# Transformer block with convolution, latent attention, gated feed-forward and final norm

A Trainium2 kernel in Tile, and a series of changes to it. Each change is traced through the code, then its result is given.

The kernel runs one transformer block on 1024 tokens: RMS norm, a short convolution branch, latent attention over eight heads, a gated feed-forward with convolutions, a gated embedding and a final norm. In the main products each float32 operand is split into a high and a low float32r part, and TensorE sums three products per tile in PSUM; the up projection uses seven Winograd products per unit, taken from `TERMS`. ScalarE, VectorE and GPSIMD split and normalise, ScalarE and VectorE evacuate PSUM, and `x1d`, `x2d`, `pjd` and `gud` park intermediates in DRAM. TensorE runs in code order throughout and VectorE only inside `dve_order`; elsewhere the scheduler may reorder ready work, and semaphores derived from the tile accesses order readers and writers. Python-side `defer`, `tick` and `flush` decide where delayed norm work is emitted.

## The inputs

The reference program's inputs, by name, type and shape:

~~~text
x: float32 [1, 1024, 1024]
p: float32 [1, 1, 1024, 256]
norm_mix_g: float32 [1, 1024]
w_in: float32 [1, 1024, 1952]
conv_w: float32 [1, 3, 512]
q_norm_g: float32 [1, 256]
w_uq: float32 [1, 256, 768]
kv_norm_g: float32 [1, 128]
w_ukv: float32 [1, 128, 1024]
w_o: float32 [1, 1024, 1024]
norm_ffn_g: float32 [1, 1024]
w_up: float32 [1, 1024, 5632]
ffn_conv_w: float32 [1, 3, 5632]
ffn_conv_b: float32 [1, 5632]
w_down: float32 [1, 2816, 1024]
ple_norm_g: float32 [1, 1024]
w_ple_gate: float32 [1, 1024, 1024]
w_ple_proj: float32 [1, 256, 1024]
final_norm_g: float32 [1024]
~~~

## The kernel

This version passes the check below.

~~~python
from contextlib import ExitStack
import concourse.bass as bass
import concourse.tile as tile
from concourse import mybir
from concourse._compat import with_exitstack
F32 = mybir.dt.float32
FR = mybir.dt.float32r
I32 = mybir.dt.int32
AF = mybir.ActivationFunctionType
ALU = mybir.AluOpType
AX = mybir.AxisListType
P = 128
S = 1024
D = 1024
H = 8
NC_ = D // P
NFF = 22
EPS = 1e-6
SCALE = 96.0 ** -0.5
GROUPS = [3, 3, 3, 3, 3, 3, 4]
POOLW = 256
ACTN = (0, 3, 6)
V_MIX, V_FFN, V_PLE, V_FIN, V_Q, V_KV, V_CW, V_FW, V_FB = 0, 8, 16, 24, 32, 34, 35, 47, 179
NV = 223
U_CONV, U_OC, U_OM, U_UP, U_GATE, U_PROJ = 0, 12, 16, 20, 64, 72
@with_exitstack
def tile_block(ctx, tc, xT, pT, wlat, wun, wdn, wuq, wukv, vecs, cst, out):
    nc = tc.nc
    mm = nc.tensor.matmul
    act = nc.scalar.activation
    tt = nc.vector.tensor_tensor
    ptt = nc.gpsimd.tensor_tensor
    stt = nc.vector.scalar_tensor_tensor
    ctx.enter_context(tc.manual_schedule(engines={mybir.EngineType.PE}))
    def pool(name, side, bufs=1):
        st = ExitStack()
        p = st.enter_context(tc.tile_pool(name=name, bufs=bufs, side=side, reuse_waits="tile"))
        return p, st.close
    const, const_done = pool("const", "left")
    wp, wp_done = pool("wp", "left", 2)
    tmp, tmp_done = pool("tmp", "left", 4)
    pst = ExitStack()
    ps = pst.enter_context(tc.tile_pool(name="ps", bufs=2, space=bass.MemoryType.PSUM, reuse_waits="tile"))
    ps_done = pst.close
    dram = ctx.enter_context(tc.tile_pool(name="dram", bufs=1, space=bass.MemoryType.DRAM))
    f = lambda t: t.bitcast(F32)
    HALF = [slice(0, 512), slice(512, 1024)]
    tpool = [tmp]
    def ft(dt=F32, shape=None):
        return tpool[0].tile(shape or [P, S], dt, name="tmp")
    def big():
        return ps.tile([P, S], F32, name="big")
    smallf = [lambda: ps.tile([P, 512], F32, name="small", bufs=4)]
    def small():
        return smallf[0]()
    def halves(p):
        return [p[:, s] for s in HALF]
    def pieces(acc):
        if isinstance(acc, list):
            return [(acc[i], HALF[i]) for i in range(2)]
        return [(acc, slice(0, S))]
    clock = [0.0]
    later = []
    def defer(us, fn):
        later.append((clock[0] + us, len(later), fn))
    def tick(us):
        clock[0] += us
        while True:
            due = [x for x in later if x[0] <= clock[0]]
            if not due:
                return
            x = min(due)
            later.remove(x)
            x[2]()
    def flush():
        while later:
            x = min(later)
            later.remove(x)
            x[2]()
    vec = const.tile([P, NV], F32, name="vec")
    nc.scalar.dma_start(out=vec, in_=vecs)
    ident = const.tile([P, P], F32, name="ident")
    ones = const.tile([P, 1], F32, name="ones")
    nc.vector.memset(ones, 1.0)
    onesr = const.tile([P, P], FR, name="onesr")
    nc.vector.memset(f(onesr), 1.0)
    eps = const.tile([P, 1], F32, name="eps")
    nc.vector.memset(eps, EPS)
    warm = const.tile([P, 1], F32, name="warm")
    act(out=warm, in_=eps, func=AF.Copy)
    def vc(i):
        return vec[:, i:i + 1]
    def load_raw(src, n=1024, eng=None):
        raw = wp.tile([P, n], F32, name="wraw", bufs=3)
        (eng or nc.sync).dma_start(out=raw, in_=src)
        return raw
    loeng = [nc.gpsimd]
    def load_unit(src, n=1024, to=None):
        raw = load_raw(src, n)
        wh, wl = to or (wp.tile([P, n], FR, name="whi"), wp.tile([P, n], FR, name="wlo"))
        act(out=wh, in_=raw, func=AF.Copy)
        loeng[0].tensor_tensor(out=wl, in0=raw, in1=f(wh), op=ALU.subtract)
        return wh, wl
    tiny = []
    def gemm(acc, wh, wl, xh, xl, first, last, sl=HALF, more=False):
        hv = acc if isinstance(acc, list) else halves(acc)
        for w, x, a, z in ((wh, xh, first, False), (wh, xl, False, False), (wl, xh, False, last)):
            for p, s in zip(hv, sl):
                mm(p, w, x[:, s], start=a, stop=z, skip_group_check=more)
                for fn in tiny[0:2]:
                    fn()
                del tiny[0:2]
        tick(0.00127 * sum(x.stop - x.start for x in sl))
    def blocks(acc, w, base, xh, xl, ks, n):
        for k in ks:
            c = slice((base + k) * P, (base + k) * P + P)
            gemm(acc, w[0][:, c], w[1][:, c], xh[k], xl[k], k == 0, k == n - 1)
    def unit_gemm(u, xh, xl, acc=None):
        w = load_unit(wun[u])
        acc = acc or big()
        blocks(acc, w, 0, xh, xl, range(8), 8)
        return acc
    def rsqrt(y, v, t):
        ts = nc.vector.tensor_scalar
        yi = y.bitcast(I32)
        ts(out=yi, in0=v.bitcast(I32), scalar1=1, scalar2=None, op0=ALU.logical_shift_right)
        ts(out=yi, in0=yi, scalar1=-1.0, scalar2=float(0x5F3759DF), op0=ALU.mult, op1=ALU.add)
        for _ in range(3):
            act(out=t, in_=y, func=AF.Square)
            stt(out=t, in0=t, scalar=-0.5, in1=v, op0=ALU.mult, op1=ALU.mult)
            stt(out=y, in0=t, scalar=1.5, in1=y, op0=ALU.add, op1=ALU.mult)
    def rbc(ss, dim, r, wait, then, gap=0.5, sh=None, sl=None):
        n = ss.shape[1]
        sh = sh or ft(FR)[:, 0:n]
        sl = sl or ft(FR)[:, 0:n]
        nc.vector.tensor_copy(out=sh, in_=ss)
        tt(out=sl, in0=ss, in1=f(sh), op=ALU.subtract)
        q = ft()[:, 0:n]
        parts = [slice(c, min(c + 512, n)) for c in range(0, n, 512)]
        def part(i):
            s = parts[i]
            p = small()[:, 0:s.stop - s.start]
            mm(p, onesr, sh[:, s], start=True, stop=False)
            mm(p, onesr, sl[:, s], start=False, stop=True)
            act(out=ss[:, s], in_=p, func=AF.Identity, scale=1.0 / dim, bias=eps)
            rsqrt(r[:, s], ss[:, s], q[:, s])
            if i + 1 < len(parts):
                defer(gap, lambda: part(i + 1))
            else:
                then(r)
        defer(wait, lambda: part(0))
    def keep(n):
        p = small()
        for _ in range(n):
            mm(p, onesr, hh[0][:, 0:512], start=True, stop=True)
    def rbc_last(sums, dim, then):
        n = sums[0].shape[1] // P
        p8 = small()
        for t in range(n):
            for i, ss in enumerate(sums):
                mm(p8[:, t:t + 1], ss[:, t * P:t * P + P], ones, start=i == 0, stop=i == len(sums) - 1)
        v, y, t = [const.tile([P, n], F32, name=m) for m in ("rv", "ry", "rt")]
        nc.vector.tensor_scalar(out=v, in0=p8[:, 0:n], scalar1=1.0 / dim, scalar2=EPS, op0=ALU.mult, op1=ALU.add)
        act(out=t, in_=v, func=AF.Sqrt)
        nc.vector.reciprocal(out=y, in_=t)
        stt(out=t, in0=y, scalar=-0.5, in1=y, op0=ALU.mult, op1=ALU.mult)
        tt(out=t, in0=t, in1=v, op=ALU.mult)
        stt(out=y, in0=t, scalar=1.5, in1=y, op0=ALU.add, op1=ALU.mult)
        keep(5)
        p = small()[:, 0:n * P]
        for t in range(n):
            mm(p[:, t * P:t * P + P], y[:, t:t + 1].to_broadcast([P, P]), ident, start=True, stop=True)
        then(p)
    def norm(sh, sl, dim):
        n = sh.shape[1] // P
        ys = []
        ts, vt = nc.vector.tensor_scalar, nc.vector.tensor_tensor
        p8 = []
        def first():
            p8.append(small())
            for t in range(n):
                for i, z in enumerate((sh, sl)):
                    tiny.append(lambda t=t, i=i, z=z: mm(p8[0][:, 2 * t:2 * t + 2], z[:, t * P:t * P + P], onesr[:, 0:2], start=i == 0, stop=i == 1))
        def root():
            v, y, t = [const.tile([P, 8], F32, name=m, bufs=2)[:, 0:n] for m in ("nv", "ny", "nt")]
            yh, yl = [const.tile([P, 8], FR, name=m, bufs=2)[:, 0:n] for m in ("nyh", "nyl")]
            ts(out=v, in0=p8[0][:, 0:2 * n:2], scalar1=1.0 / dim, scalar2=EPS, op0=ALU.mult, op1=ALU.add)
            yi = y.bitcast(I32)
            ts(out=yi, in0=v.bitcast(I32), scalar1=1, scalar2=None, op0=ALU.logical_shift_right)
            ts(out=yi, in0=yi, scalar1=-1.0, scalar2=float(0x5F3759DF), op0=ALU.mult, op1=ALU.add)
            for _ in range(3):
                vt(out=t, in0=y, in1=y, op=ALU.mult)
                stt(out=t, in0=t, scalar=-0.5, in1=v, op0=ALU.mult, op1=ALU.mult)
                stt(out=y, in0=t, scalar=1.5, in1=y, op0=ALU.add, op1=ALU.mult)
            nc.vector.tensor_copy(out=yh, in_=y)
            vt(out=yl, in0=y, in1=f(yh), op=ALU.subtract)
            ys.extend((yh, yl))
        rs = []
        def second():
            for t in range(n):
                if t % 4 == 0:
                    rs.append(small()[:, 0:min(4, n - t) * P])
                c = t % 4 * P
                for i, y in enumerate(ys):
                    tiny.append(lambda p=rs[-1][:, c:c + P], y=y[:, t:t + 1], i=i: mm(p, y.to_broadcast([P, P]), identr, start=i == 0, stop=i == 1))
        return first, root, second, rs
    def conv3(src, w, bias):
        t = ft()
        if bias is None:
            act(out=t, in_=src, func=AF.Copy, scale=vc(w + 1))
        else:
            act(out=t, in_=src, func=AF.Identity, scale=vc(w + 1), bias=vc(bias))
        stt(out=t[:, 1:S], in0=src[:, 0:S - 1], scalar=vc(w), in1=t[:, 1:S], op0=ALU.mult, op1=ALU.add)
        stt(out=t[:, 0:S - 1], in0=src[:, 1:S], scalar=vc(w + 2), in1=t[:, 0:S - 1], op0=ALU.mult, op1=ALU.add)
        return t
    def split(src, hi, lo, eng=None):
        nc.scalar.copy(out=hi, in_=src)
        (eng or nc.gpsimd).tensor_tensor(out=lo, in0=src, in1=f(hi), op=ALU.subtract)
    def split_gain(x, g, hi, lo):
        act(out=hi, in_=x, func=AF.Copy, scale=g)
        stt(out=lo, in0=x, scalar=g, in1=f(hi), op0=ALU.mult, op1=ALU.subtract)
    def square_acc(ss, x, first, eng=None):
        if first:
            act(out=ss, in_=x, func=AF.Square)
        else:
            q = ft()[:, 0:x.shape[1]]
            act(out=q, in_=x, func=AF.Square)
            (eng or nc.gpsimd).tensor_tensor(out=ss, in0=ss, in1=q, op=ALU.add)
    def times(out_, acc, b):
        for p, s in pieces(acc):
            tt(out=out_[:, s], in0=p, in1=b[:, s], op=ALU.mult)
    latp, lat_done = pool("latp", "left")
    hp, h_done = pool("hp", "right")
    rawp, raw_done = pool("rawp", "right")
    qh = [latp.tile([P, S], FR, name=f"qh{i}") for i in range(2)]
    ql = [latp.tile([P, S], FR, name=f"ql{i}") for i in range(2)]
    kvh = latp.tile([P, S], FR, name="kvh")
    kvl = latp.tile([P, S], FR, name="kvl")
    T = latp.tile([P, S], F32, name="ropet")
    kth = [latp.tile([P, S], FR, name=f"kth{i}") for i in range(3)]
    ktl = [latp.tile([P, S], FR, name=f"ktl{i}") for i in range(3)]
    hh = [hp.tile([P, S], FR, name=f"hh{c}") for c in range(NC_)]
    hl = [hp.tile([P, S], FR, name=f"hl{c}") for c in range(NC_)]
    ss = rawp.tile([P, S], F32, name="ss")
    pq = [big(), big()]
    pkv = [small(), small()]
    pkr = [small(), small()]
    nc.vector.memset(f(hl[7])[:, 0:512], 1.0)
    for _ in range(8):
        mm(pkr[1], onesr, hl[7][:, 0:512], start=True, stop=True)
    for c in range(NC_):
        raw = load_raw(wlat[c], 448)
        x = ft()
        if c == 0:
            for s in HALF:
                nc.sync.dma_start(out=x[:, s], in_=xT[c][:, s])
        else:
            nc.sync.dma_start(out=x, in_=xT[c])
        if c == 1:
            nc.sync.dma_start(out=ident, in_=cst[:, S:S + P])
        wh = wp.tile([P, 512], FR, name="whi")
        wl = wp.tile([P, 384], FR, name="wlo")
        nc.vector.tensor_copy(out=wh[:, 0:384], in_=raw[:, 0:384])
        nc.vector.tensor_copy(out=wh[:, 448:512], in_=raw[:, 384:448])
        if c == 0:
            for s in HALF:
                nc.vector.tensor_scalar(out=hh[c][:, s], in0=x[:, s], scalar1=vc(V_MIX), scalar2=None, op0=ALU.mult)
            for s in HALF:
                stt(out=hl[c][:, s], in0=x[:, s], scalar=vc(V_MIX), in1=f(hh[c])[:, s], op0=ALU.mult, op1=ALU.subtract)
        else:
            split_gain(x, vc(V_MIX + c), hh[c], hl[c])
        tt(out=wl, in0=raw[:, 0:384], in1=f(wh)[:, 0:384], op=ALU.subtract)
        tt(out=wh[:, 384:448], in0=raw[:, 384:448], in1=f(wh)[:, 448:512], op=ALU.subtract)
        square_acc(ss, x, c == 0, nc.vector)
        a, z = c == 0, c == NC_ - 1
        gemm(pq[0], wh[:, 0:128], wl[:, 0:128], hh[c], hl[c], a, z)
        gemm(pq[1], wh[:, 128:256], wl[:, 128:256], hh[c], hl[c], a, z)
        gemm(pkv, wh[:, 256:384], wl[:, 256:384], hh[c], hl[c], a, z)
        for h in range(2):
            mm(pkr[h], wh[:, 384:512], hh[c][:, HALF[h]], start=a, stop=False)
        for h in range(2):
            mm(pkr[h], wh[:, 384:512], hl[c][:, HALF[h]], start=False, stop=z)
        tick(0.87)
    nc.sync.dma_start(out=T, in_=cst[:, 0:S])
    rawq = [rawp.tile([P, S], F32, name=f"rawq{i}") for i in range(2)]
    rawkv = rawp.tile([P, S], F32, name="rawkv")
    rawkr = rawp.tile([P, S], F32, name="rawkr")
    nc.vector.tensor_copy(out=rawq[0], in_=pq[0])
    nc.scalar.copy(out=rawq[1], in_=pq[1])
    krt = ft()
    for h in range(2):
        s = HALF[h]
        nc.scalar.copy(out=rawkv[:, s], in_=pkv[h])
        nc.scalar.copy(out=krt[64:128, s], in_=pkr[h][0:64])
        tt(out=rawkr[64:128, s], in0=pkr[h][64:128], in1=krt[64:128, s], op=ALU.add)
    def lat_norm(rows, dim, g, his, los):
        for i, t in enumerate(rows):
            square_acc(ss, t, i == 0)
        def then(r):
            for i, t in enumerate(rows):
                stt(out=t, in0=t, scalar=vc(g + i), in1=r, op0=ALU.mult, op1=ALU.mult)
                split(t, his[i], los[i])
        r = rawp.tile([P, S], F32, name="rbc")
        defer(14.0, lambda: rbc(ss, dim, r, 10.0, then, sh=kth[1], sl=kth[2]))
    r1 = [None]
    def lat_q():
        for t in rawq:
            ptt(out=t, in0=t, in1=r1[0], op=ALU.mult)
        lat_norm(rawq, 256, V_Q, qh, ql)
    def lat_kv():
        ptt(out=rawkv, in0=rawkv, in1=r1[0], op=ALU.mult)
        lat_norm([rawkv], 128, V_KV, [kvh], [kvl])
    def k_split(b, r, c, src):
        act(out=kth[b][r, c], in_=src, func=AF.Copy, scale=SCALE)
        stt(out=ktl[b][r, c], in0=src, scalar=SCALE, in1=f(kth[b])[r, c], op0=ALU.mult, op1=ALU.subtract)
    def lat_kr():
        tt(out=rawkr[64:128], in0=rawkr[64:128], in1=r1[0][64:128], op=ALU.mult)
        tt(out=rawkr[64:128], in0=rawkr[64:128], in1=T[64:128], op=ALU.mult)
        sw = ft()
        nc.scalar.copy(out=sw[64:96], in_=rawkr[96:128])
        nc.scalar.copy(out=sw[96:128], in_=rawkr[64:96])
        tt(out=sw[64:128], in0=sw[64:128], in1=rawkr[64:128], op=ALU.add)
        k_split(0, slice(64, 128), slice(0, S), sw[64:128])
        for i in range(1, 3):
            nc.vector.tensor_copy(out=kth[i][64:128], in_=f(kth[0])[64:128])
            nc.vector.tensor_copy(out=ktl[i][64:128], in_=f(ktl[0])[64:128])
    def set_r1(r):
        r1[0] = r
        defer(10, lat_q)
        defer(42, lat_kv)
        defer(80, lat_kr)
    rbc(ss, D, hp.tile([P, S], F32, name="rbc"), 6.0, set_r1)
    ycp, yc_done = pool("ycp", "left")
    yh, yl = [], []
    for b in range(4):
        pc = unit_gemm(U_CONV + 3 * b, hh, hl)
        t0 = ft()
        times(t0, pc, r1[0])
        pg = unit_gemm(U_CONV + 3 * b + 1, hh, hl)
        ptt(out=t0, in0=t0, in1=r1[0], op=ALU.mult)
        tt(out=t0, in0=pg, in1=t0, op=ALU.mult)
        t1 = conv3(t0, V_CW + 3 * b, None)
        ptt(out=t1, in0=t1, in1=r1[0], op=ALU.mult)
        pb = unit_gemm(U_CONV + 3 * b + 2, hh, hl)
        tt(out=t1, in0=pb, in1=t1, op=ALU.mult)
        a = ycp.tile([P, S], FR, name=f"ych{b}")
        z = ycp.tile([P, S], FR, name=f"ycl{b}")
        split(t1, a, z)
        yh.append(a)
        yl.append(z)
    flush()
    raw_done()
    h_done()
    yp, y_done = pool("yp", "right")
    atp, at_done = pool("atp", "right")
    YH = [yp.tile([P, S], FR, name=f"ymh{i}") for i in range(4)]
    YL = [yp.tile([P, S], FR, name=f"yml{i}") for i in range(4)]
    V = [atp.tile([P, H, P], FR, name=f"v{k}") for k in range(8)]
    kwh = atp.tile([P, 512], FR, name="kwh")
    kwl = atp.tile([P, 512], FR, name="kwl")
    raw = load_raw(wukv)
    vwh = atp.tile([P, 512], FR, name="vwh")
    vwl = atp.tile([P, 512], FR, name="vwl")
    nc.scalar.copy(out=vwh, in_=raw[:, 512:1024])
    ptt(out=vwl, in0=raw[:, 512:1024], in1=f(vwh), op=ALU.subtract)
    nc.scalar.copy(out=kwh, in_=raw[:, 0:512])
    ptt(out=kwl, in0=raw[:, 0:512], in1=f(kwh), op=ALU.subtract)
    def v_chunk(k):
        c = slice(k * P, k * P + P)
        p = small()
        mm(p, kvh[:, c], vwh, start=True, stop=False)
        mm(p, kvh[:, c], vwl, start=False, stop=False)
        mm(p, kvl[:, c], vwh, start=False, stop=True)
        p3 = p.rearrange("p (h v) -> p h v", v=64)
        nc.scalar.copy(out=V[k][:, :, 0:64], in_=p3)
        tt(out=V[k][:, :, 64:128], in0=p3, in1=f(V[k])[:, :, 0:64], op=ALU.subtract)
        tick(0.65)
    def k_pair(h, n):
        p = small()
        c = slice(h * 64, h * 64 + P)
        gemm([p], kwh[:, c], kwl[:, c], kvh, kvl, True, True, [HALF[n]])
        for i in range(2):
            k_split((h + i) % 3, slice(0, 64), HALF[n], p[i * 64:i * 64 + 64])
    uq = [None]
    def q_head(h, n):
        if h % 2 == 0 and n == 0:
            uq[0] = load_unit(wuq[h // 2], 512)
        if n == 0:
            qT[h] = [atp.tile([P, S], FR, name=m, bufs=2) for m in ("qth", "qtl")]
        p = small()
        s = HALF[n]
        wh, wl = uq[0]
        for k in range(2):
            c = slice(k * 256 + (h % 2) * P, k * 256 + (h % 2) * P + P)
            gemm([p], wh[:, c], wl[:, c], qh[k], ql[k], k == 0, k == 1, [s])
        q = ft()[:, 0:512]
        tt(out=q, in0=p, in1=T[:, s], op=ALU.mult)
        split(q, qT[h][0][:, s], qT[h][1][:, s])
    qT = {}
    x1d = dram.tile([NC_, P, S], F32, name="x1d")
    oc = {}
    ow = {}
    def out_conv(d, ks):
        if d % 2 == 0 and ks[0] == 0:
            ow[d // 2] = load_unit(wun[U_OC + d // 2])
        if d not in oc:
            oc[d] = [small(), small()] if d == 7 else big()
        blocks(oc[d], ow[d // 2], d % 2 * 4, yh, yl, ks, 4)
        if ks[-1] == 3:
            x = ft()
            nc.sync.dma_start(out=x, in_=xT[d])
            for p, s in pieces(oc[d]):
                tt(out=x[:, s], in0=p, in1=x[:, s], op=ALU.add)
            nc.sync.dma_start(out=x1d[d], in_=x)
    NT = 8 * H
    E_ = {}
    PT = {}
    def scores(i):
        h = i // 8
        c = slice(i % 8 * P, i % 8 * P + P)
        qa, qz = qT[h]
        ka, kz = kth[h % 3], ktl[h % 3]
        p = big()
        for s in HALF:
            mm(p[:, s], qa[:, c], ka[:, s], start=True, stop=False)
        for s in HALF:
            mm(p[:, s], qa[:, c], kz[:, s], start=False, stop=False)
        for s in HALF:
            mm(p[:, s], qz[:, c], ka[:, s], start=False, stop=True)
        m = const.tile([P, 1], F32, name="mx", bufs=4)
        su = const.tile([P, 1], F32, name="sm", bufs=4)
        nc.vector.tensor_reduce(m, p, AX.X, ALU.max, negate=True)
        e = ft()
        act(out=e, in_=p, func=AF.Exp, bias=m, accum_out=su)
        nc.vector.reciprocal(out=su, in_=su)
        w = S - POOLW
        if i % 8 in ACTN:
            act(out=e[:, 0:w], in_=e[:, 0:w], func=AF.Copy, scale=su)
        else:
            nc.vector.tensor_scalar(out=e[:, 0:w], in0=e[:, 0:w], scalar1=su, scalar2=None, op0=ALU.mult)
        if POOLW:
            nc.gpsimd.tensor_scalar(out=e[:, w:S], in0=e[:, w:S], scalar1=su, scalar2=None, op0=ALU.mult)
        E_[i] = e
        tick(1.3)
    def transposes(i):
        if i % 2 == 0:
            PT[i // 2] = (ptp.tile([P, 8, 256], FR, name="pth"), ptp.tile([P, 8, 256], FR, name="ptl"))
        pth, ptl = PT[i // 2]
        e = E_.pop(i)
        qs = slice(i % 2 * P, i % 2 * P + P)
        for g in range(2):
            t = small().rearrange("p (k q) -> p k q", q=P)
            for k in range(4):
                nc.tensor.transpose(t[:, k, :], e[:, (g * 4 + k) * P:(g * 4 + k) * P + P], ident)
            ks = slice(g * 4, g * 4 + 4)
            nc.scalar.copy(out=pth[:, ks, qs], in_=t)
            tt(out=ptl[:, ks, qs], in0=t, in1=f(pth)[:, ks, qs], op=ALU.subtract)
        tick(0.87)
    def values(j):
        h = j // 4
        pth, ptl = PT.pop(j)
        o = small()[:, 0:256]
        for k in range(8):
            if k < 7:
                mm(o, V[k][:, h, :], pth[:, k, :], start=k == 0, stop=False)
            mm(o[0:64], V[k][:, h, 0:64], ptl[:, k, :], start=False, stop=False)
        mm(o, V[7][:, h, :], pth[:, 7, :], start=False, stop=True)
        b = slice(h % 2 * 64, h % 2 * 64 + 64)
        c = slice(j % 4 * 256, j % 4 * 256 + 256)
        y = yp.tile([P, 256], F32, name="yt", bufs=3)
        nc.scalar.copy(out=y[b], in_=o[64:128])
        tt(out=y[b], in0=o[0:64], in1=y[b], op=ALU.add)
        nc.gpsimd.tensor_copy(out=YH[h // 2][b, c], in_=y[b])
        ptt(out=YL[h // 2][b, c], in0=y[b], in1=f(YH[h // 2])[b, c], op=ALU.subtract)
        tick(1.75)
    out_conv(0, [0, 1, 2])
    out_conv(1, [0, 1, 2])
    for k in range(2):
        v_chunk(k)
        out_conv(k, [3])
    for d in range(2, NC_):
        if d == 7:
            scores(0)
        out_conv(d, [0, 1, 2, 3])
        if d == 7:
            scores(1)
        v_chunk(d)
        if d in (3, 4):
            k_pair(0, d - 3)
        if d in (4, 5):
            q_head(0, d - 4)
    yc_done()
    ptp, pt_done = pool("ptp", "left", 2)
    for i in range(NT):
        h = i // 8
        if i + 2 < NT:
            scores(i + 2)
        transposes(i)
        if i % 2 == 0 and i >= 2:
            values(i // 2 - 1)
        if i % 8 in (0, 1) and h % 2 == 1 and h < H - 1:
            k_pair(h + 1, i % 8)
        if i % 8 in (2, 4) and h < H - 1:
            q_head(h + 1, i % 8 // 2 - 1)
    at_done()
    pt_done()
    lat_done()
    xt, xt_done = pool("xt", "left", 9)
    sp, s_done = pool("sp", "left")
    tmpb, tmpb_done = pool("tmpb", "left", 4)
    identr = sp.tile([P, P], FR, name="identr")
    nc.scalar.copy(out=identr, in_=ident)
    x1 = [xt.tile([P, S], F32, name="xt") for c in range(NC_)]
    for d in range(NC_):
        nc.sync.dma_start(out=x1[d], in_=x1d[d])
    x2d = dram.tile([NC_, P, S], F32, name="x2d")
    accs = {}
    ws = {}
    def out_mla(d, ks):
        if d % 2 == 0 and ks[0] == 0:
            ws[d // 2] = load_unit(wun[U_OM + d // 2])
        if d not in accs:
            accs[d] = [small(), small()] if d in (2, 7) else big()
        blocks(accs[d], ws[d // 2], d % 2 * 4, YH, YL, ks, 4)
    loeng[0] = nc.vector
    out_mla(0, [0, 1, 2])
    out_mla(1, [0, 1, 2])
    values(NT // 2 - 1)
    out_mla(2, [0, 1, 2])
    ss = ft()
    ph, wj = [], []
    dve_order = ExitStack()
    for d in range(NC_):
        out_mla(d, [3] if d < 3 else [0, 1, 2, 3])
        if d < 7:
            for p, s in pieces(accs[d]):
                tt(out=x1[d][:, s], in0=p, in1=x1[d][:, s], op=ALU.add)
            square_acc(ss, x1[d], d == 0, nc.vector)
        nc.sync.dma_start(out=x2d[d], in_=x1[d]) if d < 7 else None
        if d in (3, 4):
            raw = load_raw(pT[d - 3])
            ph.append((tmpb.tile([P, S], FR, name="tmp"), tmpb.tile([P, S], FR, name="tmp")))
            split(raw, *ph[-1], nc.vector)
        if d == 5:
            wj.append(load_unit(wun[U_PROJ]))
    y_done()
    T1S, T2S = HALF
    def stationary(g, u, n, mid, mk, later):
        lo, hi = slice(0, n), slice(n, 2 * n)
        a = {}
        def put(names, src, h, z, eng):
            nc.scalar.copy(out=h, in_=src)
            eng.tensor_tensor(out=z, in0=src, in1=f(h), op=ALU.subtract)
            for i, m in enumerate(names):
                c = slice(i * n, i * n + n)
                a[m] = (h[:, c], z[:, c])
        w2 = lambda m: wp.tile([P, 2 * n], FR, name=m)
        put(["a11", "a12"], g, w2("whi"), w2("wlo"), nc.vector)
        s14, s23 = mk("s14"), mk("s23")
        tt(out=s14[:, lo], in0=u[:, lo], in1=u[:, hi], op=ALU.add)
        tt(out=s23[:, lo], in0=s14[:, lo], in1=g[:, lo], op=ALU.subtract)
        tt(out=s14[:, hi], in0=g[:, hi], in1=s23[:, lo], op=ALU.subtract)
        tt(out=s23[:, hi], in0=g[:, lo], in1=u[:, lo], op=ALU.subtract)
        put(["s1", "s4"], s14, mid(2), mid(2), nc.vector)
        def rest():
            put(["s2", "s3"], s23, mid(2), mid(2), nc.vector)
            put(["a22"], u[:, hi], mid(1), mid(1), nc.gpsimd)
        if later is None:
            rest()
        else:
            later.append(rest)
        return a
    FULL = [slice(0, 512)]
    TERMS = {1: ("a11", "b11"), 2: ("a12", "b21"), 3: ("s4", "b22"), 4: ("a22", "t4"),
             5: ("s1", "t1"), 6: ("s2", "t2"), 7: ("s3", "t3")}
    BANK = {1: 0, 2: 0, 6: 1, 7: 1, 4: 1, 5: 2, 3: 2}
    FIRST = (1, 6, 5)
    class Unit:
        def __init__(self, a, bs, read):
            self.a, self.bs, self.read, self.banks = a, bs, read, {}
        def step(self, i):
            m = BANK[i]
            if i in FIRST:
                self.banks[m] = bank()
            p = self.banks[m]
            wh, wl = self.a[TERMS[i][0]]
            n = len(self.bs)
            for k, b in enumerate(self.bs):
                c = slice(k * P, k * P + P)
                xh, xl = b[TERMS[i][1]]
                gemm([p], wh[:, c], wl[:, c], xh, xl, i in FIRST and k == 0, k == n - 1, FULL, i not in FIRST)
            self.read(i, p)
    held = [None]
    def run(unit):
        for i in (1, 6, 5, 2, 7, 3):
            unit.step(i)
            if i == 1 and held[0]:
                held[0].step(4)
        held[0] = unit
    def run_last():
        held[0].step(4)
        held[0] = None
    bxp, bx_done = pool("bx", "right")
    pjd = dram.tile([NC_, P, S], F32, name="pjd")
    gud = dram.tile([NFF, P, S], F32, name="gud")
    hf = []
    b1 = lambda: bxp.tile([P, 512], FR, name="b1", bufs=24)
    b2 = lambda: bxp.tile([P, S], FR, name="b2", bufs=8)
    bt = lambda: xt.tile([P, S], FR, name="xt")
    def up_moving(rs, then):
        sub = ALU.subtract
        bs = [{} for _ in range(4)]
        low = [None]
        def scaled(c, i):
            o = x1[c][:, HALF[i]]
            stt(out=o, in0=o, scalar=vc(V_FFN + c), in1=rs[i], op0=ALU.mult, op1=ALU.mult)
        def diff(o, p, q):
            tt(out=o, in0=p, in1=q, op=sub)
        def behind(fn):
            if low[0]:
                low[0]()
            low[0] = fn
        def put(src, h, z):
            nc.scalar.copy(out=h, in_=src)
            behind(lambda: diff(z, src, f(h)))
            return h, z
        y1 = [[x1[k][:, s] for s in HALF] for k in range(4)]
        y2 = [[x1[k + 4][:, s] for s in HALF] for k in range(4)]
        for k in range(4):
            scaled(k, 0)
            bs[k]["b11"] = put(y1[k][0], b1(), b1())
        behind(None)
        then()
        for k in range(4):
            scaled(k, 1)
            diff(y1[k][0], y1[k][1], y1[k][0])
            bs[k]["t1"] = put(y1[k][0], b1(), b1())
        for k in range(4):
            scaled(k + 4, 0)
            scaled(k + 4, 1)
            h, z = put(x1[k + 4], b2(), b2())
            for m, s in zip(("b21", "b22"), HALF):
                bs[k][m] = (h[:, s], z[:, s])
        behind(None)
        for k in range(4):
            diff(y1[k][1], y2[k][1], y1[k][1])
            bs[k]["t3"] = put(y1[k][1], b1(), b1())
            diff(y2[k][1], y2[k][1], y1[k][0])
        hz = {}
        for n, k in ((2, 0), (2, 1), (4, 0), (2, 2), (4, 1), (4, 2), (2, 3), (4, 3)):
            if n == 2:
                hz[k] = bt(), bt()
            else:
                diff(y2[k][0], y2[k][0], y2[k][1])
            s = HALF[n == 2]
            bs[k][f"t{n}"] = put(y2[k][n == 2], hz[k][0][:, s], hz[k][1][:, s])
        behind(None)
        hf.extend(bs)
    def embed_weights(j):
        wj.append(load_unit(wun[U_PROJ + 1][:, j * 512:j * 512 + 512], 512, (b1(), b1())))
    def embed(d):
        acc = [bank(), bank()]
        w, base = (wj[0], d * 256) if d < 4 else (wj[d // 2 - 1], d % 2 * 256)
        for k in range(2):
            c = slice(base + k * P, base + k * P + P)
            gemm(acc, w[0][:, c], w[1][:, c], ph[k][0], ph[k][1], k == 0, k == 1)
        t = ft()
        for p, s in pieces(acc):
            nc.scalar.copy(out=t[:, s], in_=p)
        nc.scalar.dma_start(out=pjd[d], in_=t)
    def up_unit(c, later=None):
        raws = [load_raw(wun[U_UP + 2 * c + j]) for j in range(2)]
        mid = lambda n: sp.tile([P, n * 512], FR, name=f"wm{n}", bufs=6 if n == 2 else 4)
        a = stationary(raws[0], raws[1], 512, mid, lambda m: sp.tile([P, S], F32, name=m), later)
        ag, au = tmp.tile([P, S], F32, name="tmp"), tmp.tile([P, S], F32, name="tmp")
        add = lambda o, p, q: tt(out=o, in0=p, in1=q, op=ALU.add)
        out_, half = [], []
        def read(i, p):
            g1, g2, u1, u2 = ag[:, T1S], ag[:, T2S], au[:, T1S], au[:, T2S]
            if i == 1:
                nc.scalar.copy(out=u1, in_=p)
            elif i == 5:
                add(u2, p, u1)
            elif i == 2:
                nc.scalar.copy(out=g1, in_=p)
            elif i == 7:
                add(u2, p, u2)
            elif i in (3, 6):
                add(g2, p, g2 if half else u1)
                half.append(i)
            else:
                add(u1, p, u1)
                tpool[0] = tmpb
                t = conv3(au, V_FW + 6 * c + 3, V_FB + 2 * c + 1)
                tt(out=t, in0=out_[0], in1=t, op=ALU.mult)
                nc.sync.dma_start(out=gud[c], in_=t)
            if i in (3, 6) and len(half) == 2:
                tpool[0] = tmpb
                t = conv3(ag, V_FW + 6 * c, V_FB + 2 * c)
                act(out=t, in_=t, func=AF.Silu)
                out_.append(t)
        return Unit(a, hf, read)
    pair = [up_unit(0)]
    weights1 = []
    dve_order.enter_context(tc.manual_schedule(engines={mybir.EngineType.DVE}))
    sq, sh, sl = ft(), ft(FR), xt.tile([P, S], FR, name="xt")
    for p, s in pieces(accs[7]):
        tt(out=x1[7][:, s], in0=p, in1=x1[7][:, s], op=ALU.add)
        act(out=sq[:, s], in_=x1[7][:, s], func=AF.Square)
    for s in HALF:
        tt(out=ss[:, s], in0=ss[:, s], in1=sq[:, s], op=ALU.add)
        nc.vector.tensor_copy(out=sh[:, s], in_=ss[:, s])
        tt(out=sl[:, s], in0=ss[:, s], in1=f(sh)[:, s], op=ALU.subtract)
    nc.sync.dma_start(out=x2d[7], in_=x1[7])
    ps_done()
    pb = ctx.enter_context(tc.tile_pool(name="pb", bufs=8, space=bass.MemoryType.PSUM, reuse_waits="tile"))
    def bank():
        return pb.tile([P, 512], F32, name="bk")
    smallf[0] = bank
    norm_first, norm_root, norm_second, rs = norm(sh, sl, D)
    for j in range(2):
        embed_weights(j)
    for d in range(6):
        if d == 2:
            norm_first()
        if d == 4:
            norm_second()
        embed(d)
        if d == 2:
            norm_root()
        if d == 4:
            up_moving(rs, lambda: pair.append(up_unit(1, weights1)))
    dve_order.close()
    weights1.pop()()
    for i in (1, 5, 2, 3, 6, 7, 4):
        for unit in pair:
            unit.step(i)
        if i == 1:
            embed(6)
            embed(7)
    for c in range(2, NFF):
        run(up_unit(c))
    run_last()
    tmpb_done()
    s_done()
    xt_done()
    bx_done()
    tpool[0] = tmp
    loeng[0] = nc.vector
    xp, x_done = pool("xp", "left")
    x1 = [xp.tile([P, S], F32, name=f"x{c}") for c in range(NC_)]
    gp, g_done = pool("gp", "right", 12)
    gt = lambda: gp.tile([P, S], FR, name="gu")
    hh, hl, wg = [], [], []
    def gate_unit():
        d = len(wg)
        wg.append(load_unit(wun[U_GATE + d], to=(gt(), gt()) if d < 6 else None))
    col = 0
    c0 = 0
    for g, n in enumerate(GROUPS):
        last = g == len(GROUPS) - 1
        gu = []
        for k in range(n):
            y = ft()
            nc.sync.dma_start(out=y, in_=gud[c0 + k])
            gu.append((gt(), gt()))
            split(y, *gu[-1], nc.vector)
        if g == 0:
            for d in range(NC_):
                nc.sync.dma_start(out=x1[d], in_=x2d[d])
        gh, gl = [x[0] for x in gu], [x[1] for x in gu]
        for d in range(NC_):
            if d % 2 == 0:
                w = load_unit(wdn[:, col:col + 2 * n * P], 2 * n * P)
                col += 2 * n * P
            if d == 0:
                p01 = [[bank(), bank()] for _ in range(2)]
                for i in range(2):
                    blocks(p01[i], w, i * n, gh, gl, range(2), n)
            p = p01[d] if d < 2 else [bank(), bank()]
            blocks(p, w, d % 2 * n, gh, gl, range(2 if d < 2 else 0, n), n)
            for q, s in pieces(p):
                tt(out=x1[d][:, s], in0=q, in1=x1[d][:, s], op=ALU.add)
            if last:
                hh.append(xp.tile([P, S], FR, name=f"hh{d}"))
                hl.append(xp.tile([P, S], FR, name=f"hl{d}"))
                split_gain(x1[d], vc(V_PLE + d), hh[d], hl[d])
                if d in (1, 3, 5):
                    gate_unit()
        c0 += n
    tl, tl_done = pool("tl", "left")
    r3 = [None]
    gate_pend = []
    last_sq = []
    PARTS = [(0, 512), (512, 768), (768, 1024)]
    sf = [tl.tile([P, b - a], F32, name=f"sf{i}") for i, (a, b) in enumerate(PARTS)]
    pjs = {}
    def gate_evac(i, d, pg, pj):
        a, b = PARTS[i]
        s = slice(a, b)
        gz = ft()
        g, z = gz[:, 0:b - a], gz[:, 512:512 + b - a]
        tt(out=g, in0=pg, in1=r3[0][:, s], op=ALU.mult)
        act(out=g, in_=g, func=AF.Sigmoid)
        if b == S and d == NC_ - 1:
            act(out=warm, in_=g[:, 0:1], func=AF.Sqrt)
        tt(out=z, in0=pj, in1=g, op=ALU.mult)
        tt(out=x1[d][:, s], in0=x1[d][:, s], in1=z, op=ALU.add)
        if b == S and d >= 6:
            tt(out=z, in0=x1[d][:, s], in1=x1[d][:, s], op=ALU.mult)
            last_sq.append(z)
        elif d == 0:
            act(out=sf[i], in_=x1[d][:, s], func=AF.Square)
        else:
            act(out=g, in_=x1[d][:, s], func=AF.Square)
            tt(out=sf[i], in0=sf[i], in1=g, op=ALU.add)
        if b == S and d in (0, 1, 4):
            act(out=x1[d][:, s], in_=x1[d][:, s], func=AF.Copy, scale=vc(V_FIN + d))
    def set_r3(r):
        r3[0] = r
        while gate_pend:
            gate_evac(*gate_pend.pop(0))
    def final(i):
        a, b = PARTS[i]
        def put(d, o, r):
            stt(out=o, in0=x1[d][:, a:b], scalar=vc(V_FIN + d), in1=r, op0=ALU.mult, op1=ALU.mult)
        def put_late(d, r):
            o = x1[d][:, a:b]
            put(d, o, r)
            nc.sync.dma_start(out=out[d][:, a:b], in_=o)
        def run(r):
            if b < S:
                for d in range(NC_):
                    defer((9.0 + 2.0 * d) if a == 0 else 0.8 + 1.2 * d, lambda d=d: put_late(d, r))
                return
            rs = tl.tile([P, b - a], F32, name="rf")
            nc.scalar.copy(out=rs, in_=r)
            for i, (d0, d1) in enumerate(((2, 3), (0, 5), (1, 6), (4, 7))):
                o = ft(F32, [P, 2, b - a])
                for j, d in enumerate((d0, d1)):
                    if d in (0, 1, 4):
                        ptt(out=o[:, j], in0=x1[d][:, a:b], in1=rs, op=ALU.mult)
                    else:
                        put(d, o[:, j], r)
                eng = nc.scalar if i % 2 else nc.sync
                eng.dma_start(out=out[d0:d1 + 1:d1 - d0, :, a:b].rearrange("d p t -> p d t"), in_=o)
        return run
    ss = xp.tile([P, S], F32, name="ss")
    for d in range(NC_):
        square_acc(ss, x1[d], d == 0, nc.vector)
    rbc(ss, D, xp.tile([P, S], F32, name="rbc"), 16.0, set_r3)
    for i, (a, b) in enumerate(PARTS):
        s = slice(a, b)
        ps2 = []
        for d in range(NC_):
            if d == len(wg):
                gate_unit()
            w = wg[d]
            pj = tl.tile([P, 512], F32, name="pj", bufs=4)[:, 0:b - a]
            nc.sync.dma_start(out=pj, in_=pjd[d][:, s])
            def gate(pg, w, ks):
                for k in ks:
                    c = slice(k * P, k * P + P)
                    gemm([pg], w[0][:, c], w[1][:, c], hh[k], hl[k], k == 0, k == NC_ - 1, [s])
            if i == d == 0:
                for j in range(2):
                    ps2.append(bank())
                    gate(ps2[j], wg[j], range(7))
            if i == 0 and d < 2:
                pg = ps2[d]
                gate(pg, w, [7])
            else:
                pg = bank()[:, 0:b - a]
                gate(pg, w, range(8))
            if r3[0] is None:
                gate_pend.append((i, d, pg, pj))
            else:
                gate_evac(i, d, pg, pj)
        if b < S:
            rbc(sf[i], D, tl.tile([P, b - a], F32, name=f"rf{i}"), 8.0, final(i))
        else:
            keep(9)
            rbc_last([sf[i]] + last_sq, D, final(i))
    flush()
    tl_done()
    g_done()
    x_done()
    tmp_done()
    wp_done()
    const_done()
def _constants():
    import numpy as np
    dim = 32
    pos = np.arange(S, dtype=np.float32)
    inv = (np.float32(10000.0) ** (-np.arange(0, dim, 2, dtype=np.float32) / np.float32(dim))).astype(np.float32)
    ang = pos[None, :] * inv[:, None]
    cos, sin = np.cos(ang), np.sin(ang)
    c = np.zeros((P, S + P), np.float32)
    c[0:64, 0:S] = 1.0
    c[64:80, 0:S] = cos
    c[80:96, 0:S] = cos
    c[96:112, 0:S] = -sin
    c[112:128, 0:S] = sin
    c[:, S:] = np.eye(P, dtype=np.float32)
    return c
def kernel(**inputs):
    import numpy as np
    import concourse.bacc as bacc
    from concourse.bass_utils import run_bass_kernel_spmd
    a = {k: np.asarray(v) for k, v in inputs.items()}
    cat = np.concatenate
    def chunks(w):
        return w.reshape(-1, P, w.shape[1])
    def unit(w):
        return np.ascontiguousarray(chunks(w).transpose(1, 0, 2)).reshape(P, -1)
    def units_dk(w, per):
        k, n = w.shape[0] // P, w.shape[1] // P
        t = w.reshape(k, P, n // per, per, P).transpose(2, 1, 3, 0, 4)
        return [t[i].reshape(P, -1) for i in range(n // per)]
    w_in, w_o, w_up, w_dn = a["w_in"][0], a["w_o"][0], a["w_up"][0], a["w_down"][0]
    us = []
    for b in range(4):
        for o in (0, 1024, 512):
            us.append(unit(w_in[:, o + b * P:o + b * P + P]))
    us += units_dk(w_o[0:512], 2)
    us += units_dk(w_o[512:1024], 2)
    for c in range(NFF):
        for o in (0, NFF * P):
            us.append(unit(w_up[:, o + c * P:o + c * P + P]))
    dn = []
    c0 = 0
    for n in GROUPS:
        dn += units_dk(w_dn[c0 * P:(c0 + n) * P], 2)
        c0 += n
    for d in range(NC_):
        us.append(unit(a["w_ple_gate"][0][:, d * P:d * P + P]))
    us += units_dk(a["w_ple_proj"][0], 4)
    def swap(w):
        return cat([w[..., 16:32], w[..., 0:16]], -1)
    kr = w_in[:, 1920:1952]
    wlat = cat([w_in[:, 1536:1952], swap(kr)], 1).reshape(NC_, P, 448)
    uq = a["w_uq"][0].reshape(2, P, H, 96)
    uq = cat([uq, swap(uq[..., 64:96])], -1)
    uq = uq.reshape(2, P, 4, 256).transpose(2, 1, 0, 3).reshape(4, P, 512)
    ukv = a["w_ukv"][0].reshape(P, H, 2, 64).transpose(0, 2, 1, 3).reshape(P, 1024)
    def col(v):
        return v.reshape(-1, P).T
    def convw(w):
        n = w.shape[1] // P
        return w.reshape(3, n, P).transpose(2, 1, 0)
    fw = convw(a["ffn_conv_w"][0]).reshape(P, 2, NFF, 3).transpose(0, 2, 1, 3).reshape(P, -1)
    fb = col(a["ffn_conv_b"][0]).reshape(P, 2, NFF).transpose(0, 2, 1).reshape(P, -1)
    vecs = cat([col(a["norm_mix_g"][0]), col(a["norm_ffn_g"][0]), col(a["ple_norm_g"][0]),
                col(a["final_norm_g"]), col(a["q_norm_g"][0]), col(a["kv_norm_g"][0]),
                convw(a["conv_w"][0]).reshape(P, -1), fw, fb], 1)
    arrs = {
        "xT": a["x"][0].T.reshape(NC_, P, S),
        "pT": a["p"][0, 0].T.reshape(2, P, S),
        "wlat": wlat,
        "wun": np.stack(us),
        "wdn": cat(dn, 1),
        "wuq": uq,
        "wukv": ukv,
        "vecs": vecs,
        "cst": _constants(),
    }
    nc = bacc.Bacc("TRN2", target_bir_lowering=False, num_devices=1, dynamic_dma_scratch_size=1024)
    arrays, args = {}, []
    for k, v in arrs.items():
        v = np.ascontiguousarray(v)
        assert v.dtype == np.float32
        arrays[f"in_{k}_dram"] = v
        args.append(nc.dram_tensor(f"in_{k}_dram", v.shape, F32, kind="ExternalInput").ap())
    args.append(nc.dram_tensor("out_0_dram", (NC_, P, S), F32, kind="ExternalOutput").ap())
    with tile.TileContext(nc, schedule_with_timeline_sim=True) as tc:
        tile_block(tc, *args)
    r = run_bass_kernel_spmd(nc, [arrays], core_ids=[0])
    o = r.results[0]["out_0_dram"]
    return np.ascontiguousarray(o.reshape(D, S).T).reshape(1, S, D)
~~~

## The check

Each version is built for the chip and then run in the instruction-level simulator with its race detector on. The run must end, and the outputs must be finite and agree with the reference within bounds. A version can fail by a data race (a PSUM bank conflict among them), a semaphore race, a deadlock, NaN or inf, wrong values, a read of memory that it has not written, or a refusal by the build. The simulator fills memory that was never written with NaN and refuses most reads of bytes that still belong to an earlier tile. Tile gives a tile its slot at its first write; tiles of one tag take their slots in the order in which the code first writes them, while other ready work may be reordered; a deadlock over slots is found when the kernel is built.

## Change 1, to the kernel above

~~~diff
--- before.py
+++ after.py
@@ -785,6 +785,7 @@
                 hh.append(xp.tile([P, S], FR, name=f"hh{d}"))
                 hl.append(xp.tile([P, S], FR, name=f"hl{d}"))
                 split_gain(x1[d], vc(V_PLE + d), hh[d], hl[d])
+                square_acc(ss, x1[d], d == 0, nc.vector)
                 if d in (1, 3, 5):
                     gate_unit()
         c0 += n
@@ -806,7 +807,7 @@
             act(out=warm, in_=g[:, 0:1], func=AF.Sqrt)
         tt(out=z, in0=pj, in1=g, op=ALU.mult)
         tt(out=x1[d][:, s], in0=x1[d][:, s], in1=z, op=ALU.add)
-        if b == S and d >= 6:
+        if b == S and d == NC_ - 1:
             tt(out=z, in0=x1[d][:, s], in1=x1[d][:, s], op=ALU.mult)
             last_sq.append(z)
         elif d == 0:
@@ -831,7 +832,7 @@
         def run(r):
             if b < S:
                 for d in range(NC_):
-                    defer((9.0 + 2.0 * d) if a == 0 else 0.8 + 1.2 * d, lambda d=d: put_late(d, r))
+                    defer(9.0 + 2.0 * d, lambda d=d: put_late(d, r))
                 return
             rs = tl.tile([P, b - a], F32, name="rf")
             nc.scalar.copy(out=rs, in_=r)
~~~

The change adds `square_acc(ss, x1[d], d == 0, nc.vector)` to the last down-projection group, narrows the `last_sq` branch to the final chunk, and gives both early parts the same `put_late` delays. Two things are to be checked: whether the tile that `ss` names in that group has a `tmp` slot compatible with `ag` and `au` of both paired units, and whether `sf[2]` plus `last_sq` covers all eight squares once.

In the last group `ss` still names the tile of `ss = ft()`, one of four `tmp` slots, now live until chunk 7. Three slots remain for the pair. First writes run `au` of unit 0, `au` of unit 1, two `embed` tiles freed by their stores, `ag` of unit 0, `ag` of unit 1. The last waits for `ag` of unit 0, which `conv3(ag, ...)` finishes after that unit's step 6. On TensorE that step precedes unit 1's step 6, the pair holds at most six of eight banks, and `conv3` writes to `tmpb`. Nothing in this chain needs `ag` of unit 1, so no circle forms. Later units need two `au` and one `ag` at once, which is three.

For the last part, `sf[2]` takes chunk 0's square, chunks 1 to 6 reach the `else` branch, and chunk 7 alone enters `last_sq`. `rbc_last` sums two operands, so eight squares count once. `rbc` itself reads the `xp` tile filled afterwards. Late `put_late` calls are issued by `flush()`, before `tl_done()`.

Verdict: it passes the check.

Result: the version passed the check.

## Change 2, to the kernel above

~~~diff
--- before.py
+++ after.py
@@ -182,6 +182,8 @@
                 for i, z in enumerate((sh, sl)):
                     tiny.append(lambda t=t, i=i, z=z: mm(p8[0][:, 2 * t:2 * t + 2], z[:, t * P:t * P + P], onesr[:, 0:2], start=i == 0, stop=i == 1))
         def root():
+            while tiny:
+                tiny.pop(0)()
             v, y, t = [const.tile([P, 8], F32, name=m, bufs=2)[:, 0:n] for m in ("nv", "ny", "nt")]
             yh, yl = [const.tile([P, 8], FR, name=m, bufs=2)[:, 0:n] for m in ("nyh", "nyl")]
             ts(out=v, in0=p8[0][:, 0:2 * n:2], scalar1=1.0 / dim, scalar2=EPS, op0=ALU.mult, op1=ALU.add)
@@ -509,6 +511,7 @@
     sp, s_done = pool("sp", "left")
     tmpb, tmpb_done = pool("tmpb", "left", 4)
     identr = sp.tile([P, P], FR, name="identr")
+    r2 = sp.tile([P, 512], F32, name="r2")
     nc.scalar.copy(out=identr, in_=ident)
     x1 = [xt.tile([P, S], F32, name="xt") for c in range(NC_)]
     for d in range(NC_):
@@ -607,19 +610,28 @@
     b1 = lambda: bxp.tile([P, 512], FR, name="b1", bufs=24)
     b2 = lambda: bxp.tile([P, S], FR, name="b2", bufs=8)
     bt = lambda: xt.tile([P, S], FR, name="xt")
+    low = [None]
+    bs = [{} for _ in range(4)]
+    def behind(fn):
+        if low[0]:
+            low[0]()
+        low[0] = fn
+    def raw_moving(name, c0, tiles):
+        for k in range(4):
+            x, g = x1[c0 + k][:, T1S], vc(V_FFN + c0 + k)
+            h, z = tiles(k)
+            act(out=h, in_=x, func=AF.Copy, scale=g)
+            behind(lambda x=x, g=g, h=h, z=z: stt(out=z, in0=x, scalar=g, in1=f(h), op0=ALU.mult, op1=ALU.subtract))
+            bs[k][name] = (h, z)
+        behind(None)
     def up_moving(rs, then):
         sub = ALU.subtract
-        bs = [{} for _ in range(4)]
-        low = [None]
+        nc.scalar.copy(out=r2, in_=rs[0])
         def scaled(c, i):
             o = x1[c][:, HALF[i]]
             stt(out=o, in0=o, scalar=vc(V_FFN + c), in1=rs[i], op0=ALU.mult, op1=ALU.mult)
         def diff(o, p, q):
             tt(out=o, in0=p, in1=q, op=sub)
-        def behind(fn):
-            if low[0]:
-                low[0]()
-            low[0] = fn
         def put(src, h, z):
             nc.scalar.copy(out=h, in_=src)
             behind(lambda: diff(z, src, f(h)))
@@ -651,6 +663,7 @@
             if n == 2:
                 hz[k] = bt(), bt()
             else:
+                scaled(k + 4, 0)
                 diff(y2[k][0], y2[k][0], y2[k][1])
             s = HALF[n == 2]
             bs[k][f"t{n}"] = put(y2[k][n == 2], hz[k][0][:, s], hz[k][1][:, s])
@@ -658,12 +671,14 @@
         hf.extend(bs)
     def embed_weights(j):
         wj.append(load_unit(wun[U_PROJ + 1][:, j * 512:j * 512 + 512], 512, (b1(), b1())))
-    def embed(d):
+    def embed(d, between=None):
         acc = [bank(), bank()]
         w, base = (wj[0], d * 256) if d < 4 else (wj[d // 2 - 1], d % 2 * 256)
         for k in range(2):
             c = slice(base + k * P, base + k * P + P)
             gemm(acc, w[0][:, c], w[1][:, c], ph[k][0], ph[k][1], k == 0, k == 1)
+            if k == 0 and between:
+                between()
         t = ft()
         for p, s in pieces(acc):
             nc.scalar.copy(out=t[:, s], in_=p)
@@ -677,12 +692,10 @@
         out_, half = [], []
         def read(i, p):
             g1, g2, u1, u2 = ag[:, T1S], ag[:, T2S], au[:, T1S], au[:, T2S]
-            if i == 1:
-                nc.scalar.copy(out=u1, in_=p)
+            if i in (1, 2):
+                tt(out=u1 if i == 1 else g1, in0=p, in1=r2, op=ALU.mult)
             elif i == 5:
                 add(u2, p, u1)
-            elif i == 2:
-                nc.scalar.copy(out=g1, in_=p)
             elif i == 7:
                 add(u2, p, u2)
             elif i in (3, 6):
@@ -718,21 +731,23 @@
         return pb.tile([P, 512], F32, name="bk")
     smallf[0] = bank
     norm_first, norm_root, norm_second, rs = norm(sh, sl, D)
+    b2s = [(b2(), b2()) for _ in range(4)]
+    raw_moving("b11", 0, lambda k: (b1(), b1()))
+    embed(0)
+    embed(1, norm_first)
+    norm_root()
     for j in range(2):
         embed_weights(j)
-    for d in range(6):
-        if d == 2:
-            norm_first()
-        if d == 4:
-            norm_second()
-        embed(d)
-        if d == 2:
-            norm_root()
-        if d == 4:
-            up_moving(rs, lambda: pair.append(up_unit(1, weights1)))
+    raw_moving("b21", 4, lambda k: [z[:, T1S] for z in b2s[k]])
+    embed(2)
+    norm_second()
+    embed(3)
+    up_moving(rs, lambda: pair.append(up_unit(1, weights1)))
     dve_order.close()
     weights1.pop()()
-    for i in (1, 5, 2, 3, 6, 7, 4):
+    embed(4)
+    embed(5)
+    for i in (1, 2, 5, 3, 6, 7, 4):
         for unit in pair:
             unit.step(i)
         if i == 1:
~~~

The change feeds `b11` and `b21` from unnormalised `x1` through `raw_moving`, multiplies by `r2` in `read`, and reorders the embeds, norm and unit steps. Two things are to be checked: whether the results of steps 1 and 2 carry the factor `rs[0]` exactly once between `bs` and `r2`, and whether `y2[k][0]` is scaled exactly once before `t4` is formed from it.

`raw_moving` stores `b11` and `b21` as `x1` times the gain, without `rs`. `up_moving` then works on the same dictionaries: after `scaled(k, 0)` it runs `bs[k]["b11"] = put(y1[k][0], b1(), b1())`, and after `scaled(k + 4, 0)` it runs `bs[k][m] = (h[:, s], z[:, s])` for `b21`. `hf.extend(bs)` hands these dictionaries to the units, and `step` looks a term up only when it issues matmuls. Steps 1 and 2 therefore stream operands that already hold `rs[0]`, and `tt(out=u1 if i == 1 else g1, in0=p, in1=r2, op=ALU.mult)` applies it again. Both results carry `rs[0]` squared, and `u1` passes the error on to `u2` and `g2`.

`y2[k][0]` is scaled in the `b21` loop, and `scaled(k + 4, 0)` stands once more before `diff(y2[k][0], y2[k][0], y2[k][1])`. The first term of `t4` gets gain and `rs[0]` twice. This second fault enters the sums at step 4, the last of seven; the first enters at step 1. The feed-forward output is finite and wrong.

Verdict: it gives wrong values.

Result: the version gave wrong values.

~~~text
output 0 (1, 1024, 1024): relative error 1.088e+00 (under 2e-2 is asked for); farthest at (0, 144, 178): -805.7442016601562 for 396.24285888671875
~~~

## Change 3, to the kernel above

~~~diff
--- before.py
+++ after.py
@@ -182,6 +182,8 @@
                 for i, z in enumerate((sh, sl)):
                     tiny.append(lambda t=t, i=i, z=z: mm(p8[0][:, 2 * t:2 * t + 2], z[:, t * P:t * P + P], onesr[:, 0:2], start=i == 0, stop=i == 1))
         def root():
+            while tiny:
+                tiny.pop(0)()
             v, y, t = [const.tile([P, 8], F32, name=m, bufs=2)[:, 0:n] for m in ("nv", "ny", "nt")]
             yh, yl = [const.tile([P, 8], FR, name=m, bufs=2)[:, 0:n] for m in ("nyh", "nyl")]
             ts(out=v, in0=p8[0][:, 0:2 * n:2], scalar1=1.0 / dim, scalar2=EPS, op0=ALU.mult, op1=ALU.add)
@@ -509,6 +511,7 @@
     sp, s_done = pool("sp", "left")
     tmpb, tmpb_done = pool("tmpb", "left", 4)
     identr = sp.tile([P, P], FR, name="identr")
+    r2 = sp.tile([P, 512], F32, name="r2")
     nc.scalar.copy(out=identr, in_=ident)
     x1 = [xt.tile([P, S], F32, name="xt") for c in range(NC_)]
     for d in range(NC_):
@@ -607,19 +610,28 @@
     b1 = lambda: bxp.tile([P, 512], FR, name="b1", bufs=24)
     b2 = lambda: bxp.tile([P, S], FR, name="b2", bufs=8)
     bt = lambda: xt.tile([P, S], FR, name="xt")
+    low = [None]
+    bs = [{} for _ in range(4)]
+    def behind(fn):
+        if low[0]:
+            low[0]()
+        low[0] = fn
+    def raw_moving(name, c0, tiles):
+        for k in range(4):
+            x, g = x1[c0 + k][:, T1S], vc(V_FFN + c0 + k)
+            h, z = tiles(k)
+            act(out=h, in_=x, func=AF.Copy, scale=g)
+            behind(lambda x=x, g=g, h=h, z=z: stt(out=z, in0=x, scalar=g, in1=f(h), op0=ALU.mult, op1=ALU.subtract))
+            bs[k][name] = (h, z)
+        behind(None)
     def up_moving(rs, then):
         sub = ALU.subtract
-        bs = [{} for _ in range(4)]
-        low = [None]
+        nc.scalar.copy(out=r2, in_=rs[0])
         def scaled(c, i):
             o = x1[c][:, HALF[i]]
             stt(out=o, in0=o, scalar=vc(V_FFN + c), in1=rs[i], op0=ALU.mult, op1=ALU.mult)
         def diff(o, p, q):
             tt(out=o, in0=p, in1=q, op=sub)
-        def behind(fn):
-            if low[0]:
-                low[0]()
-            low[0] = fn
         def put(src, h, z):
             nc.scalar.copy(out=h, in_=src)
             behind(lambda: diff(z, src, f(h)))
@@ -628,19 +640,14 @@
         y2 = [[x1[k + 4][:, s] for s in HALF] for k in range(4)]
         for k in range(4):
             scaled(k, 0)
-            bs[k]["b11"] = put(y1[k][0], b1(), b1())
+            scaled(k, 1)
+            diff(y1[k][0], y1[k][1], y1[k][0])
+            bs[k]["t1"] = put(y1[k][0], b1(), b1())
         behind(None)
         then()
         for k in range(4):
-            scaled(k, 1)
-            diff(y1[k][0], y1[k][1], y1[k][0])
-            bs[k]["t1"] = put(y1[k][0], b1(), b1())
-        for k in range(4):
-            scaled(k + 4, 0)
             scaled(k + 4, 1)
-            h, z = put(x1[k + 4], b2(), b2())
-            for m, s in zip(("b21", "b22"), HALF):
-                bs[k][m] = (h[:, s], z[:, s])
+            bs[k]["b22"] = put(y2[k][1], b2s[k][0][:, T2S], b2s[k][1][:, T2S])
         behind(None)
         for k in range(4):
             diff(y1[k][1], y2[k][1], y1[k][1])
@@ -658,12 +665,14 @@
         hf.extend(bs)
     def embed_weights(j):
         wj.append(load_unit(wun[U_PROJ + 1][:, j * 512:j * 512 + 512], 512, (b1(), b1())))
-    def embed(d):
+    def embed(d, between=None):
         acc = [bank(), bank()]
         w, base = (wj[0], d * 256) if d < 4 else (wj[d // 2 - 1], d % 2 * 256)
         for k in range(2):
             c = slice(base + k * P, base + k * P + P)
             gemm(acc, w[0][:, c], w[1][:, c], ph[k][0], ph[k][1], k == 0, k == 1)
+            if k == 0 and between:
+                between()
         t = ft()
         for p, s in pieces(acc):
             nc.scalar.copy(out=t[:, s], in_=p)
@@ -677,12 +686,10 @@
         out_, half = [], []
         def read(i, p):
             g1, g2, u1, u2 = ag[:, T1S], ag[:, T2S], au[:, T1S], au[:, T2S]
-            if i == 1:
-                nc.scalar.copy(out=u1, in_=p)
+            if i in (1, 2):
+                tt(out=u1 if i == 1 else g1, in0=p, in1=r2, op=ALU.mult)
             elif i == 5:
                 add(u2, p, u1)
-            elif i == 2:
-                nc.scalar.copy(out=g1, in_=p)
             elif i == 7:
                 add(u2, p, u2)
             elif i in (3, 6):
@@ -718,21 +725,23 @@
         return pb.tile([P, 512], F32, name="bk")
     smallf[0] = bank
     norm_first, norm_root, norm_second, rs = norm(sh, sl, D)
+    b2s = [(b2(), b2()) for _ in range(4)]
+    raw_moving("b11", 0, lambda k: (b1(), b1()))
+    embed(0)
+    embed(1, norm_first)
+    norm_root()
     for j in range(2):
         embed_weights(j)
-    for d in range(6):
-        if d == 2:
-            norm_first()
-        if d == 4:
-            norm_second()
-        embed(d)
-        if d == 2:
-            norm_root()
-        if d == 4:
-            up_moving(rs, lambda: pair.append(up_unit(1, weights1)))
+    raw_moving("b21", 4, lambda k: [z[:, T1S] for z in b2s[k]])
+    embed(2)
+    norm_second()
+    embed(3)
+    up_moving(rs, lambda: pair.append(up_unit(1, weights1)))
     dve_order.close()
     weights1.pop()()
-    for i in (1, 5, 2, 3, 6, 7, 4):
+    embed(4)
+    embed(5)
+    for i in (1, 2, 5, 3, 6, 7, 4):
         for unit in pair:
             unit.step(i)
         if i == 1:
~~~

The change builds `b11` and `b21` from unnormalised `x1`, applies `r2` in `read`, trims `up_moving` to the remaining operands, and reorders embeds and unit steps. Two things are to be checked: whether the last `t3` tiles get `b1` slots and PSUM banks suffice, and whether every product carries its normalisation factor exactly once.

Tag `b1` has 24 slots and is asked for 28 tiles: 8 for `b11`, 4 for the two `embed_weights`, 8 for `t1`, 8 for `t3`. The last four `t3` tiles wait for the weights that embeds 4 to 7 read. TensorE runs embeds 4 and 5, step 1 of both units, then embeds 6 and 7. The `rs` banks are read by the copy to `r2` and by `scaled`, ahead of `t3`. The step 1 reads are DVE work emitted after `up_moving`, so two banks may stay full; embeds 6 and 7 add four, and ScalarE empties those of embeds 4 and 5. Six of eight banks suffice, embed 7 completes, and the slots come free.

`b11` and `b21` are raw and gain their one factor from `r2`. `scaled` is called for `(k, 0)`, `(k, 1)` and `(k + 4, 1)` only, which covers `t1`, `b22`, `t3` and `t2`. Columns 0 to 511 of `x1[k + 4]`, that is `y2[k][0]`, are never scaled. `diff(y2[k][0], y2[k][0], y2[k][1])` subtracts a normalised `t2` from a raw operand without gain or `rs[0]`. Step 4 multiplies `a22` by it, and `add(u1, p, u1)` puts wrong values into `au` for the first 512 tokens of all 22 units.

Verdict: it gives wrong values.

Result: the version gave wrong values.

~~~text
output 0 (1, 1024, 1024): relative error 4.911e-01 (under 2e-2 is asked for); farthest at (0, 452, 415): 206.5432586669922 for -611.2225952148438
~~~

## Change 4, on top of change 1

~~~diff
--- before.py
+++ after.py
@@ -782,6 +782,8 @@
             for q, s in pieces(p):
                 tt(out=x1[d][:, s], in0=q, in1=x1[d][:, s], op=ALU.add)
             if last:
+                if d == 0:
+                    ss = xp.tile([P, S], F32, name="ss")
                 hh.append(xp.tile([P, S], FR, name=f"hh{d}"))
                 hl.append(xp.tile([P, S], FR, name=f"hl{d}"))
                 split_gain(x1[d], vc(V_PLE + d), hh[d], hl[d])
@@ -832,7 +834,7 @@
         def run(r):
             if b < S:
                 for d in range(NC_):
-                    defer(9.0 + 2.0 * d, lambda d=d: put_late(d, r))
+                    defer((9.0 + 2.0 * d) if a == 0 else 0.8 + 1.2 * d, lambda d=d: put_late(d, r))
                 return
             rs = tl.tile([P, b - a], F32, name="rf")
             nc.scalar.copy(out=rs, in_=r)
~~~

The change allocates an `ss` tile from `xp` at the first chunk of the last group, keeps the later `ss` allocation, and restores the shorter `put_late` delays for the middle part. Two things are to be checked: whether the second `ss` tile of that one-buffer tag can take its slot after the first's last use, and whether `rbc` receives one complete sum of eight squares.

Both allocations read `xp.tile([P, S], F32, name="ss")`, and `xp` is opened with `bufs=1`, so they share one slot. The first tile is first written by the Square of chunk 0 in the last group and last touched by the vector add of chunk 7; once the name is rebound, no line uses it. The second tile's first write, the Square of `x1[0]` in the later loop, waits for that add. The add needs `x1[7]` and a `tmp` tile, nothing derived from the second tile, so the slot comes free. The older `tmp` tile called `ss` has its last use where `sl` is formed, which leaves four slots to the paired `ag` and `au`.

`rbc(ss, D, ...)` receives the second tile. Its loop writes the square of chunk 0 and adds seven more, each read from `x1[d]` after the last group's adds. `gate_evac` changes `x1[d]` only in instructions emitted later, behind `set_r3`. The first sum has no reader. The delays only move when `put_late` is emitted, and `flush()` empties `later` before `tl_done()`.

Verdict: it passes the check.

Result: the version passed the check.

## Change 5, to the kernel above

This one passes the check and is taken as given; later changes start from it.

~~~diff
--- before.py
+++ after.py
@@ -767,7 +767,7 @@
             split(y, *gu[-1], nc.vector)
         if g == 0:
             for d in range(NC_):
-                nc.sync.dma_start(out=x1[d], in_=x2d[d])
+                nc.gpsimd.dma_start(out=x1[d], in_=x2d[d])
         gh, gl = [x[0] for x in gu], [x[1] for x in gu]
         for d in range(NC_):
             if d % 2 == 0:
~~~

## Change 6, on top of change 5

~~~diff
--- before.py
+++ after.py
@@ -755,24 +755,36 @@
     def gate_unit():
         d = len(wg)
         wg.append(load_unit(wun[U_GATE + d], to=(gt(), gt()) if d < 6 else None))
-    col = 0
-    c0 = 0
+    starts = [sum(GROUPS[:g]) for g in range(len(GROUPS))]
+    chunks = [[] for _ in GROUPS]
+    def chunk(g):
+        y = ft()
+        nc.sync.dma_start(out=y, in_=gud[starts[g] + len(chunks[g])])
+        chunks[g].append((gt(), gt()))
+        split(y, *chunks[g][-1], nc.vector)
+    order0 = ExitStack()
+    order0.enter_context(tc.manual_schedule(engines={mybir.EngineType.DVE}))
+    for d in range(NC_):
+        nc.gpsimd.dma_start(out=x1[d], in_=x2d[d])
     for g, n in enumerate(GROUPS):
         last = g == len(GROUPS) - 1
-        gu = []
-        for k in range(n):
-            y = ft()
-            nc.sync.dma_start(out=y, in_=gud[c0 + k])
-            gu.append((gt(), gt()))
-            split(y, *gu[-1], nc.vector)
+        gu = chunks[g]
+        while len(gu) < n:
+            chunk(g)
+        gh, gl = [x[0] for x in gu], [x[1] for x in gu]
+        ws = []
+        def pair(j):
+            if j < 4:
+                c = 2 * P * (4 * starts[g] + j * n)
+                ws.append(load_unit(wdn[:, c:c + 2 * n * P], 2 * n * P))
+        pair(0)
         if g == 0:
-            for d in range(NC_):
-                nc.gpsimd.dma_start(out=x1[d], in_=x2d[d])
-        gh, gl = [x[0] for x in gu], [x[1] for x in gu]
+            pair(1)
         for d in range(NC_):
             if d % 2 == 0:
-                w = load_unit(wdn[:, col:col + 2 * n * P], 2 * n * P)
-                col += 2 * n * P
+                if g and d:
+                    pair(d // 2)
+                w = ws[d // 2]
             if d == 0:
                 p01 = [[bank(), bank()] for _ in range(2)]
                 for i in range(2):
@@ -781,13 +793,18 @@
             blocks(p, w, d % 2 * n, gh, gl, range(2 if d < 2 else 0, n), n)
             for q, s in pieces(p):
                 tt(out=x1[d][:, s], in0=q, in1=x1[d][:, s], op=ALU.add)
+            if g == 0 and d % 2:
+                pair(d // 2 + 2)
+            elif g == 0 and d:
+                chunk(1)
             if last:
                 hh.append(xp.tile([P, S], FR, name=f"hh{d}"))
                 hl.append(xp.tile([P, S], FR, name=f"hl{d}"))
                 split_gain(x1[d], vc(V_PLE + d), hh[d], hl[d])
                 if d in (1, 3, 5):
                     gate_unit()
-        c0 += n
+        if g == 0:
+            order0.close()
     tl, tl_done = pool("tl", "left")
     r3 = [None]
     gate_pend = []
~~~

The change moves the `x1` loads ahead of the down projection, prefetches weight pairs and the next group's chunks during the first group, and fixes DVE order there. Two things are to be checked: whether no DVE instruction in that order waits for a `whi`, `wlo`, `gu` or `tmp` slot that only later work frees, and whether `pair` and `chunk` select the original `wdn` columns and `gud` chunks.

Under `order0` the DVE order is three chunk splits, the low parts of pairs 0 and 1, then the adds of each chunk `d`, with pair 2 after `d` = 1, pair 3 after 3 and one `chunk(1)` after 2, 4 and 6. `whi` and `wlo` have two slots each. Pair 2 takes those of pair 0, read only by the matmuls of chunks 0 and 1, which the adds just before it already awaited; pair 3 follows pair 1 and chunk 3 the same way. `if j < 4` drops pairs 4 and 5. `gu` needs 6 tiles for each of two groups, its 12 slots. A `tmp` tile `y` is read only by its own split, so the fifth and sixth find slots freed by earlier splits.

`2 * P * (4 * starts[g] + j * n)` gives 3072 + 768 × `j` for group 1, and the old `col` stood at 4 × 768 = 3072 there. `starts[g] + len(chunks[g])` is taken before the append, giving 0, 1, 2 and then 3, 4, 5; group 1's `while` makes no trip. The rebound names `ws` and `pair` have no later call from `out_mla` or `up_moving`.

Verdict: it passes the check.

Result: the version passed the check.
